# A change to a kernel

A Trainium2 kernel in Tile. Each change is traced through the code before it is run; then its result is given, and at the end why.

## The inputs

From the reference program:

~~~python
D_MODEL = 1024
BATCH = 1
SEQ = 2048
DEPTH = 2
CHUNK = 64
MIX_WIDTH = D_MODEL
ATT_HEADS = 8
ATT_HEAD_DIM = 64
ATT_WIDTH = ATT_HEADS * ATT_HEAD_DIM
LEFT_CHUNKS = 8
BAND = (LEFT_CHUNKS + 1) * CHUNK
REL_CLIP = 256
RET_HEADS = 4
RET_HEAD_DIM = 128
RET_WIDTH = RET_HEADS * RET_HEAD_DIM
SPLIT_WIDTHS = (ATT_WIDTH, ATT_WIDTH, ATT_WIDTH, ATT_WIDTH,
                RET_WIDTH, RET_WIDTH, RET_WIDTH, RET_WIDTH)
IN_WIDTH = sum(SPLIT_WIDTHS)
EPS = 1e-6
ROPE_BASE = 10000.0
NEG_INF = -1e30
kernel_name = "hybrid_chunked_attn_retention"
_drawn_inputs = setup_inputs
def setup_inputs(seed: int = 0) -> dict:
    key = jax.random.key(seed)
    kx, kg, ki, ko, kb, kf = jax.random.split(key, 6)
    x = jax.random.normal(kx, (BATCH, SEQ, D_MODEL), jnp.float32)
    positions = jnp.arange(SEQ, dtype=jnp.int32)
    norm_gain = 1.0 + 0.02 * jax.random.normal(kg, (DEPTH, D_MODEL), jnp.float32)
    w_in = jax.random.normal(ki, (DEPTH, D_MODEL, IN_WIDTH), jnp.float32) * D_MODEL ** -0.5
    w_out = jax.random.normal(ko, (DEPTH, MIX_WIDTH, D_MODEL), jnp.float32) * MIX_WIDTH ** -0.5
    rel_bias = 0.1 * jax.random.normal(kb, (DEPTH, ATT_HEADS, 2 * REL_CLIP + 1), jnp.float32)
    final_gain = 1.0 + 0.02 * jax.random.normal(kf, (D_MODEL,), jnp.float32)
    return {"x": x, "positions": positions, "norm_gain": norm_gain, "w_in": w_in,
            "w_out": w_out, "rel_bias": rel_bias, "final_gain": final_gain}
def setup_inputs(seed=0):
    import zlib
    import numpy as np
    out = dict(_drawn_inputs(seed))
    spreads = {}
    factors = {'rel_bias': 8.0, 'final_gain': 2.703}
    for name, (base, spread) in spreads.items():
        noise = np.random.default_rng([zlib.crc32(name.encode()), seed]).standard_normal(out[name].shape)
        drawn = base * np.exp(spread * noise) if base else spread * noise
        out[name] = __import__('jax').numpy.asarray(drawn.astype(out[name].dtype))
    for name, factor in factors.items():
        out[name] = (out[name] * factor).astype(out[name].dtype)
    return out
~~~

## The kernel

This version passes the check below.

~~~python
from contextlib import ExitStack
import concourse.bass as bass
import concourse.tile as tile
from concourse import mybir
from concourse.masks import make_identity
from concourse._compat import with_exitstack
F16 = mybir.dt.float16
BF16 = mybir.dt.bfloat16
F32 = mybir.dt.float32
I32 = mybir.dt.int32
AF = mybir.ActivationFunctionType
ALU = mybir.AluOpType
AX = mybir.AxisListType
PSUM = bass.MemoryType.PSUM
DRAM = bass.MemoryType.DRAM
P = 128
EPS = 1e-6
HALF_PI = 1.5707963267948966
RELW = 767
NEG = -1e20
LN_PSC = 10 * 0.6931471805599453
@with_exitstack
def hybrid_trunk(ctx: ExitStack, tc: tile.TileContext, x, pos, gain, gcol, w_in, w_out, rel, fgain,
                 invf, dmask, dcol, out):
    nc = tc.nc
    SEQ, D = x.shape
    DEPTH = w_in.shape[0]
    KT = D // P
    NT = SEQ // P
    NS = SEQ // 512
    NSW = 4
    act, dve, pool, pe, sp = nc.scalar, nc.vector, nc.gpsimd, nc.tensor, nc.sync
    cp = ctx.enter_context(tc.tile_pool(name="cp", bufs=1))
    b1 = ctx.enter_context(tc.tile_pool(name="b1", bufs=1))
    b2 = ctx.enter_context(tc.tile_pool(name="b2", bufs=2))
    b3 = ctx.enter_context(tc.tile_pool(name="b3", bufs=3))
    hp = ctx.enter_context(tc.tile_pool(name="hp", bufs=NS))
    w4 = ctx.enter_context(tc.tile_pool(name="w4", bufs=4))
    gp = ctx.enter_context(tc.tile_pool(name="gp", bufs=5))
    dp = ctx.enter_context(tc.tile_pool(name="dp", bufs=1, space=DRAM))
    psD = ctx.enter_context(tc.tile_pool(name="psD", bufs=2, space=PSUM))
    psS = ctx.enter_context(tc.tile_pool(name="psS", bufs=1, space=PSUM))
    psR = ctx.enter_context(tc.tile_pool(name="psR", bufs=4, space=PSUM))
    warm = cp.tile([P, 1], F32, tag="warm", name="warm")
    pool.memset(warm, 0.0)
    act.activation(warm, warm, AF.Exp)
    ones = cp.tile([P, 1], BF16, tag="ones", name="ones")
    pool.memset(ones, 1.0)
    ident = cp.tile([P, P], F32, tag="ident", name="ident")
    make_identity(nc, ident)
    mhalf = cp.tile([P, 1], F32, tag="mhalf", name="mhalf")
    pool.memset(mhalf, -0.5)
    invf_sb = cp.tile([P, 1], F32, tag="invf", name="invf_sb")
    gsb = cp.tile([P, DEPTH * KT], F32, tag="gsb", name="gsb")
    dcs = cp.tile([P, 12], F32, tag="dcs", name="dcs")
    y_d = [dp.tile([P, D], F32, tag=f"y_d{t}", name=f"y_d{t}") for t in range(NT)]
    x_d = [dp.tile([P, D], F32, tag=f"x_d{t}", name=f"x_d{t}") for t in range(NT)]
    tab_d = [dp.tile([2, P, 512], F32, tag=f"tab{n}", name=f"tab{n}") for n in range(NS)]
    TWO_PI = 6.283185307179586
    P1 = TWO_PI * 4096.0
    PA, PB, PC, PD = 25600.0, 134.0, 1.921875, 84.0 / 16384.0
    PE_ = P1 - PA - PB - PC - PD
    QA = 6.28125
    QB = round((TWO_PI - QA) * 2.0 ** 21) / 2.0 ** 21
    QC = TWO_PI - QA - QB
    MAGIC = 12582912.0
    PI_CL = 3.14159250259399414
    def tables(ns, wks):
        for n, wk in zip(ns, wks):
            ang, k, r, k2 = (wk[:, i, :] for i in range(4))
            pi = k2.bitcast(I32)
            for hf in range(2):
                o = n * 512 + hf * 256
                sp.dma_start(pi[hf * 64:(hf + 1) * 64, :], pos[None, o:o + 256].to_broadcast([64, 256]))
            def mulsub(dst, kk, c):
                dve.scalar_tensor_tensor(out=dst, in0=kk, scalar=-c, in1=dst, op0=ALU.mult, op1=ALU.add)
            def rnd(dst, src, mul):
                dve.tensor_scalar(dst, src, mul, MAGIC, op0=ALU.mult, op1=ALU.add)
                dve.tensor_scalar(dst, dst, -MAGIC, None, op0=ALU.add)
            dve.tensor_copy(ang, pi)
            dve.tensor_scalar(ang, ang, invf_sb[:, 0:1], None, op0=ALU.mult)
            rnd(k, ang, 1.0 / P1)
            for c in (PA, PB, PC):
                mulsub(ang, k, c)
            yield
            dve.tensor_scalar(k2, k, -(PD + PE_), None, op0=ALU.mult)
            dve.tensor_tensor(k2, k2, ang, op=ALU.add)
            rnd(k2, k2, 1.0 / TWO_PI)
            mulsub(ang, k2, QA)
            mulsub(ang, k, PD)
            yield
            mulsub(ang, k2, QB)
            mulsub(ang, k, PE_)
            mulsub(ang, k2, QC)
            yield
            dve.tensor_scalar(ang, ang, PI_CL, -PI_CL, op0=ALU.min, op1=ALU.max)
            dve.tensor_scalar(k, ang, HALF_PI, -TWO_PI, op0=ALU.is_gt, op1=ALU.mult)
            dve.tensor_tensor(k, k, ang, op=ALU.add)
            dve.tensor_scalar(k, k, HALF_PI, PI_CL, op0=ALU.add, op1=ALU.min)
            yield
        for wk in wks:
            ang, k, r, k2 = (wk[:, i, :] for i in range(4))
            act.activation(r, ang, AF.Sin)
            act.activation(k2, k, AF.Sin)
            dve.tensor_scalar(ang, r, -1.0, None, op0=ALU.mult)
        yield
        for n, wk in zip(ns, wks):
            ang, k, r, k2 = (wk[:, i, :] for i in range(4))
            for hf in range(2):
                sl = slice(hf * 64, hf * 64 + 64)
                cs = slice(hf * 256, hf * 256 + 256)
                sp.dma_start(tab_d[n][0, 0:64, cs], k2[sl, :])
                sp.dma_start(tab_d[n][0, 64:128, cs], k2[sl, :])
                sp.dma_start(tab_d[n][1, 0:64, cs], ang[sl, :])
                sp.dma_start(tab_d[n][1, 64:128, cs], r[sl, :])
            tab_done.add(n)
            yield
    class St:
        pass
    def pow2_scale(mx, lo, nm):
        e = b2.tile([P, 1], I32, tag="p2e", name=f"e{nm}")
        s = b2.tile([P, 1], I32, tag="p2s", name=f"s{nm}", bufs=8)
        i = b2.tile([P, 1], I32, tag="p2i", name=f"i{nm}", bufs=24)
        dve.tensor_scalar(mx, mx, lo, None, op0=ALU.max)
        dve.tensor_scalar(e, mx.bitcast(I32), 0x7F800000, None, op0=ALU.bitwise_and)
        dve.tensor_scalar(i, e, float(14 << 23), None, op0=ALU.subtract)
        dve.tensor_scalar(s, e, -1.0, float(268 << 23), op0=ALU.mult, op1=ALU.add)
        return s.bitcast(F32), i.bitcast(F32)
    def norm_scale(sq, nm, ig=None, k=14):
        e = b2.tile([P, 1], I32, tag="p2e", name=f"e{nm}")
        s = b2.tile([P, 1], I32, tag="p2s", name=f"s{nm}", bufs=8)
        i = b2.tile([P, 1], I32, tag="p2i", name=f"i{nm}", bufs=24)
        dve.tensor_scalar(e, sq.bitcast(I32), 24, 23, op0=ALU.logical_shift_right, op1=ALU.logical_shift_left)
        dve.tensor_scalar(s, e, -1.0, float((190 + k) << 23), op0=ALU.mult, op1=ALU.add)
        dve.tensor_scalar(i, e, float((64 - k) << 23), None, op0=ALU.add)
        if ig is not None:
            dve.tensor_tensor(i.bitcast(F32), i.bitcast(F32), ig, op=ALU.mult)
        return s.bitcast(F32), i.bitcast(F32)
    gains = {}
    def gain_load(l):
        g = gains[l]
        g.b = cp.tile([P, D], F32, tag="gb", name=f"gb{l}")
        sp.dma_start(g.b, gain[l:l + 1, :].to_broadcast([P, D]))
    def gain_scale(l):
        g = gains[l] = St()
        m = b2.tile([P, KT], F32, tag="gsq", name=f"gsq{l}")
        ss = b2.tile([P, 1], F32, tag="gss", name=f"gss{l}")
        gk = gsb[:, l * KT:(l + 1) * KT]
        dve.tensor_tensor_reduce(out=m, in0=gk, in1=gk, scale=1.0, scalar=0.0, op0=ALU.mult, op1=ALU.add, accum_out=ss)
        s_, i_ = norm_scale(allsum(lowp(ss, f"g{l}"), f"g{l}", 2.0 ** -60), f"g{l}", None, -1)
        g.i = b2.tile([P, 1], F32, tag="gi", name=f"gi{l}")
        g.m = b2.tile([P, 1], F32, tag="gm", name=f"gm{l}")
        g.e = b2.tile([P, 1], F32, tag="ge", name=f"ge{l}")
        dve.tensor_copy(g.i, i_)
        dve.scalar_tensor_tensor(out=g.m, in0=g.i, scalar=2.0 ** -20 / D, in1=g.i, op0=ALU.mult, op1=ALU.mult)
        dve.scalar_tensor_tensor(out=g.e, in0=g.i, scalar=2.0 ** -20 * EPS, in1=g.i, op0=ALU.mult, op1=ALU.mult)
    def mul_cols(tag, a, b, c, nm, bufs=4):
        t_ = b2.tile([P, 1], F32, tag=tag, name=f"{tag}{nm}", bufs=bufs)
        pool.tensor_scalar(t_, a, c, None, op0=ALU.mult)
        if b is not None:
            pool.tensor_tensor(t_, t_, b, op=ALU.mult)
        return t_
    hT = {}
    ring = {}
    def rms(xt, m, e, nm, junk, on_dve=False):
        ss = b2.tile([P, 1], F32, tag="ss", name=f"ss{nm}")
        if on_dve:
            dve.tensor_tensor_reduce(out=junk, in0=xt, in1=xt, scale=1.0, scalar=0.0, op0=ALU.mult, op1=ALU.add,
                                     accum_out=ss)
        else:
            act.activation(junk, xt, AF.Square, accum_out=ss)
        dve.tensor_scalar(ss, ss, m, e, op0=ALU.mult, op1=ALU.add)
        rs = b2.tile([P, 1], F32, tag="rs", name=f"rs{nm}")
        pool.tensor_tensor(rs, ss, mhalf, op=ALU.pow)
        return rs
    def norm(l, t, xt, sq_dve=False, mul_dve=False):
        n, a = divmod(t, 4)
        if a == 0:
            hT[l, n] = (hp.tile([P, KT, 512], F16, tag="hTh", name=f"hTh{l}_{n}"),
                        hp.tile([P, KT, 512], F16, tag="hTl", name=f"hTl{l}_{n}"))
        hh, hl = (h_[:, :, a * P:(a + 1) * P] for h_ in hT[l, n])
        nm = f"n{l}_{t}"
        rs = rms(xt if sq_dve else xt.rearrange("p (k c) -> p k c", c=P), gains[l].m, gains[l].e, nm,
                 psS.tile([P, D], F32, tag="S", name=f"pj{nm}") if sq_dve else hh, sq_dve)
        yield
        if mul_dve:
            dve.scalar_tensor_tensor(out=xt, in0=xt, scalar=rs[:, 0:1], in1=gains[l].b, op0=ALU.mult, op1=ALU.mult)
        else:
            act.activation(xt, xt, AF.Copy, scale=rs[:, 0:1])
            yield
            pool.tensor_tensor(xt, xt, gains[l].b, op=ALU.mult)
        yield
        transpose_split(xt, hh, hl, nm)
        yield
    def transpose_split(src, dh, dl, nm):
        for h in range(2):
            k0, k1 = h * KT // 2, (h + 1) * KT // 2
            pt = psR.tile([P, KT // 2, P], F32, tag="small", name=f"pt{nm}_{h}")
            for kt in range(k0, k1):
                pe.transpose(pt[:, kt - k0, :], src[:, kt * P:(kt + 1) * P], ident)
            act.activation(dh[:, k0:k1, :], pt, AF.Copy)
            dve.tensor_tensor(dl[:, k0:k1, :], pt, dh[:, k0:k1, :], op=ALU.subtract)
    TSEC = (0, 1, 4, 5)
    VSEC = (2, 6, 3, 7)
    def load_sec(src, nm, halves=False):
        v = src.rearrange("(k p) c -> p k c", p=P)
        if not halves:
            st = w4.tile([P, KT, P], F32, tag="w4", name=f"st{nm}")
            sp.dma_start(st, v)
            return [(st, 0, KT)]
        h = KT // 2
        st = [b2.tile([P, h, P], F32, tag=("rot2", "rot3")[i], name=f"st{nm}_{i}") for i in range(2)]
        for i in range(2):
            sp.dma_start(st[i], v[:, i * h:(i + 1) * h, :])
        return [(st[i], i * h, (i + 1) * h) for i in range(2)]
    keep = tc.keep_in_program_order
    def sumsq(sts, nm, dst):
        m1 = b2.tile([P, len(sts)], F32, tag="m1", name=f"m1{nm}", bufs=4)
        for i, (st, k0, k1) in enumerate(sts):
            act.activation(st if dst is None else dst[:, k0:k1, :], st, AF.Square, accum_out=m1[:, i:i + 1])
        if len(sts) == 2:
            dve.tensor_tensor(m1[:, 0:1], m1[:, 0:1], m1[:, 1:2], op=ALU.add)
        return m1[:, 0:1]
    def lowp(m1, nm):
        mb = b2.tile([P, 1], BF16, tag="mb", name=f"mb{nm}", bufs=4)
        dve.tensor_copy(mb, m1)
        return mb
    def allsum(mb, nm, lo=2.0 ** -60):
        ps = psR.tile([P, 512], F32, tag="small", name=f"ms{nm}")
        pe.matmul(ps[:, 0:1], ones.to_broadcast([P, P]), mb, start=True, stop=True)
        m2 = b2.tile([P, 1], F32, tag="m2", name=f"m2{nm}")
        dve.tensor_scalar(m2, ps[:, 0:1], lo, None, op0=ALU.max)
        return m2
    def convert(sts, dh, dl, s_, on_pool=False):
        for (st, k0, k1) in sts:
            act.activation(dh[:, k0:k1, :], st, AF.Copy, scale=s_[:, 0:1])
        yield
        for (st, k0, k1) in sts:
            if on_pool:
                pool.tensor_scalar(st, st, s_[:, 0:1], None, op0=ALU.mult)
                pool.tensor_tensor(dl[:, k0:k1, :], st, dh[:, k0:k1, :], op=ALU.subtract)
            else:
                dve.scalar_tensor_tensor(out=dl[:, k0:k1, :], in0=st, scalar=s_[:, 0:1], in1=dh[:, k0:k1, :],
                                         op0=ALU.mult, op1=ALU.subtract)
        yield
    class Grp:
        tdone = 0
        vdone = 0
    class Sections:
        def __init__(self, l, s, g, halves=False):
            g.msk = b2.tile([P, P], F32, tag="msk", name=f"msk{l}_{s}")
            sp.dma_start(g.msk, dmask[:, s, :])
            self.l, self.s, self.g, self.halves = l, s, g, halves
            self.nm = f"T{l}_{s}"
            self.sts, self.sq, self.iv, self.sv = [], [None] * 4, [None] * 4, [None] * 4
            g.h = b3.tile([P, 4, KT, P], F16, tag="wh", name=f"wh{self.nm}")
            g.l = b3.tile([P, 4, KT, P], F16, tag="wl", name=f"wl{self.nm}")
        def load(self, j):
            o = TSEC[j] * 512 + self.s * P
            self.sts.append(load_sec(w_in[self.l, :, o:o + P], f"{self.nm}{j}", self.halves))
        def square(self, j):
            nm = f"{self.nm}{j}"
            self.sq[j] = lowp(sumsq(self.sts[j], nm, self.g.h[:, j]), nm)
        def scale(self, j):
            nm = f"{self.nm}{j}"
            self.sv[j], self.iv[j] = norm_scale(allsum(self.sq[j], nm), nm, gains[self.l].i)
        def split(self, j):
            g, iv, nm = self.g, self.iv, self.nm
            yield from convert(self.sts[j], g.h[:, j], g.l[:, j], self.sv[j], (self.l, self.s, j) == (0, 0, 3))
            g.tdone = j + 1
            if j == 1:
                g.c = mul_cols("c", iv[0], iv[1], 2.0 ** 9, nm)
                g.nc = mul_cols("nc", g.c, None, -1.0, nm)
                g.ci = b2.tile([P, 1], F32, tag="ci", name=f"ci{nm}", bufs=4)
                dve.reciprocal(g.ci, g.c)
            if j == 2:
                g.urq = mul_cols("urq", iv[2], None, 2.0 ** -10, nm)
            if j == 3:
                g.urk = mul_cols("urk", iv[3], None, 2.0 ** -10, nm)
    def prep_T(l, s, g, halves=False):
        w = Sections(l, s, g, halves)
        w.load(0)
        yield
        for j in range(4):
            if j < 3:
                w.load(j + 1)
            yield
            w.square(j)
            yield
            yield
            yield
            w.scale(j)
            yield from w.split(j)
    def prep_V(l, s, g):
        nm = f"V{l}_{s}"
        g.vh = b3.tile([P, KT, 512], F16, tag="wh", name=f"wh{nm}")
        g.vl = b3.tile([P, KT, 512], F16, tag="wl", name=f"wl{nm}")
        c0 = s * P
        sts = []
        def ld(j):
            o = VSEC[j] * 512 + c0
            sts.append(load_sec(w_in[l, :, o:o + P], f"{nm}{j}"))
        def cv(j, s_):
            return convert(sts[j], g.vh[:, :, j * P:(j + 1) * P], g.vl[:, :, j * P:(j + 1) * P], s_)
        ld(0)
        ld(1)
        yield
        iv = [None] * 3
        for j in range(2):
            yield
            m1 = lowp(sumsq(sts[j], f"{nm}{j}", g.vh[:, :, j * P:(j + 1) * P]), f"{nm}{j}")
            yield
            yield
            yield
            m = allsum(m1, f"{nm}{j}")
            sv, iv[j] = norm_scale(m, f"{nm}{j}", gains[l].i)
            yield from cv(j, sv)
            ld(2 + j)
        yield
        m2 = sumsq(sts[2], f"{nm}2", g.vh[:, :, 2 * P:3 * P])
        yield
        yield
        m3 = sumsq(sts[3], f"{nm}3", g.vh[:, :, 3 * P:4 * P])
        dve.tensor_tensor(m2, m2, m3, op=ALU.add)
        m2 = lowp(m2, f"{nm}2")
        yield
        yield
        yield
        m = allsum(m2, f"{nm}2")
        sv, iv[2] = norm_scale(m, f"{nm}2", gains[l].i)
        g.urv = mul_cols("urv", iv[1], None, 2.0 ** -10, nm)
        g.ugh = mul_cols("ugh", iv[2], None, 2.0 ** -11, nm)
        g.ka = mul_cols("ka", iv[0], iv[2], 2.0 ** -5, nm)
        gk = mul_cols("gqk", iv[2], dcs[:, 4 + s:5 + s], 2.0 ** -11, nm)
        dve.tensor_tensor(gk, gk, gk, op=ALU.mult)
        dve.reciprocal(gk, gk)
        g.ra = mul_cols("ra", gk, dcs[:, 8 + s:9 + s], 1.0, nm)
        g.re = mul_cols("re", gk, None, EPS, nm)
        yield from cv(2, sv)
        yield from cv(3, sv)
        g.vdone = 4
    def prep_Omax(l, go):
        nm = f"O{l}"
        mm = b2.tile([P, 1], F32, tag="omax", name=f"omax{nm}")
        st = load_sec(w_out[l, :, 0:P], f"{nm}m0")
        for j in range(KT):
            yield
            m1 = sumsq(st, f"{nm}m{j}", None)
            if j + 1 < KT:
                st = load_sec(w_out[l, :, (j + 1) * P:(j + 2) * P], f"{nm}m{j + 1}")
            if j == 0:
                dve.tensor_copy(mm, m1)
            else:
                dve.tensor_tensor(mm, mm, m1, op=ALU.add)
        mm = lowp(mm, nm)
        yield
        yield
        m = allsum(mm, nm)
        sv, iv = norm_scale(m, nm)
        go.os = b2.tile([P, 1], F32, tag="o_s", name=f"o_s{l}")
        go.oi = b2.tile([P, 1], F32, tag="o_i", name=f"o_i{l}")
        dve.tensor_copy(go.os, sv)
        dve.tensor_copy(go.oi, iv)
        yield
    def prep_O(l, c, g, go):
        nm = f"O{l}_{c}"
        g.vh = b3.tile([P, KT, 512], F16, tag="wh", name=f"wh{nm}")
        g.vl = b3.tile([P, KT, 512], F16, tag="wl", name=f"wl{nm}")
        sts = [load_sec(w_out[l, :, c * 512:c * 512 + P], f"{nm}0")]
        yield
        for j in range(4):
            if j < 3:
                o = c * 512 + (j + 1) * P
                sts.append(load_sec(w_out[l, :, o:o + P], f"{nm}{j + 1}"))
            yield from convert(sts[j], g.vh[:, :, j * P:(j + 1) * P], g.vl[:, :, j * P:(j + 1) * P], go.os)
    toep = {}
    NH = 4 * 2 * DEPTH
    rel_d = dp.tile([NH, RELW + 1], F32, tag="rel_d", name="rel_d")
    def rel_reverse():
        c8 = (RELW + 1) // P
        rl = w4.tile([P, D], F32, tag="w4", name="rl")
        rt = b1.tile([P, c8, NH], F32, tag="dT", name="rt")
        anti = b1.tile([P, P], F32, tag="ktok", name="anti")
        pool.memset(rl[0:NH, 0:RELW + 1], 0.0)
        pool.memset(anti, 0.0)
        pool.affine_select(out=anti, in_=anti, compare_op=ALU.not_equal, fill=1.0, base=1 - P, pattern=[[1, P]],
                           channel_multiplier=1)
        sp.dma_start(rl[0:NH, 0:RELW], rel)
        yield
        ps = psR.tile([P, c8, NH], F32, tag="small", name="rlt")
        for c in range(c8):
            pe.transpose(ps[:, c, :], rl[0:NH, c * P:(c + 1) * P], ident[0:NH, 0:NH])
        dve.tensor_copy(rt, ps)
        yield
        pr = psS.tile([P, 8, P], F32, tag="S", name="rlr")
        for c in range(c8):
            pe.matmul(pr[0:NH, c8 - 1 - c, :], rt[:, c, :], anti, start=True, stop=True)
        dve.tensor_copy(rl[0:NH, 0:RELW + 1], pr[0:NH, 0:c8, :].rearrange("p c i -> p (c i)"))
        sp.dma_start(rel_d, rl[0:NH, 0:RELW + 1])
        yield
    def bias_scratch(l, s):
        for hh in range(2):
            h = 2 * s + hh
            d = dp.tile([P * RELW], F32, tag=f"toep{l}_{h}", name=f"toep{l}_{h}")
            sp.dma_start(d.rearrange("(p w) -> p w", w=RELW),
                         rel_d[l * 8 + h:l * 8 + h + 1, 1:RELW + 1].to_broadcast([P, RELW]))
            toep[l, h] = d
        yield
    def bias_tiles(l, s, g):
        g.bias = []
        for hh in range(2):
            h = 2 * s + hh
            bt = b3.tile([P, 640], F32, tag="bias", name=f"bias{l}_{h}")
            sp.dma_start(bt, toep[l, h][127:127 + P * (RELW - 1)].rearrange("(p w) -> p w", w=RELW - 1)[:, 0:640])
            pool.memset(bt[64:128, 0:64], NEG)
            pool.memset(bt[0:64, 576:640], NEG)
            pool.tensor_scalar(bt, bt, g.ci[:, 0:1], None, op0=ALU.mult)
            g.bias.append(bt)
            yield
    pipe = []
    def flow(k=0):
        if len(pipe) > k:
            pipe.pop(0)()
    deferred = []
    def later(k, fn):
        deferred.append([k, fn])
    def tick():
        due = []
        for d in deferred:
            d[0] -= 1
            if d[0] <= 0:
                due.append(d)
        for d in due:
            deferred.remove(d)
            d[1]()
    def dense_T(l, s, n, g, st):
        hh, hl = hT[l, n]
        nm = f"{l}_{s}_{n}"
        st.tabc = b1.tile([P, 512], F32, tag="tabc", name=f"tabc{nm}")
        st.tabs = b1.tile([P, 512], F32, tag="tabs", name=f"tabs{nm}")
        def tab_load():
            while n not in tab_done:
                pull(1)
            sp.dma_start(st.tabc, tab_d[n][0])
            sp.dma_start(st.tabs, tab_d[n][1])
        def evacuate(j, ps):
            if j == 0:
                st.q = b2.tile([P, 2, 2, 512], F16, tag="q", name=f"q{nm}")
                qq = b1.tile([P, 2, 512], F16, tag="qq", name=f"qq{nm}")
                act.activation(qq[:, 0, :], ps, AF.Copy, scale=2.0 ** -16)
                dve.scalar_tensor_tensor(out=qq[:, 1, :], in0=ps, scalar=2.0 ** -16, in1=qq[:, 0, :], op0=ALU.mult,
                                         op1=ALU.subtract)
                for hx in range(2):
                    for half in range(2):
                        sp.dma_start(st.q[half * 64:half * 64 + 64, hx], qq[hx * 64:hx * 64 + 64])
            elif j == 1:
                st.k = b3.tile([P, 2, 512], F16, tag="k", name=f"k{nm}")
                kk = b1.tile([P, 2, 512], F16, tag="qq", name=f"kk{nm}")
                kh, kl = kk[:, 0, :], kk[:, 1, :]
                act.activation(kh, ps, AF.Copy, scale=2.0 ** -16)
                dve.scalar_tensor_tensor(out=kl, in0=ps, scalar=2.0 ** -16, in1=kh, op0=ALU.mult, op1=ALU.subtract)
                sp.dma_start(st.k[0:64, 0, :], kh[0:64, :])
                sp.dma_start(st.k[64:128, 1, :], kh[64:128, :])
                sp.dma_start(st.k[64:128, 0, :], kl[0:64, :])
                sp.dma_start(st.k[0:64, 1, :], kl[64:128, :])
            else:
                if j == 2 and first:
                    tab_load()
                u = g.urq if j == 2 else g.urk
                rot = b2.tile([P, 512], F32, tag=f"rot{j}", name=f"rot{nm}_{j}")
                act.activation(rot, ps, AF.Copy, scale=u[:, 0:1])
                def swap(rot=rot, j=j):
                    swp = b1.tile([P, 512], F32, tag="swp", name=f"swp{nm}_{j}")
                    sp.dma_start(swp[0:64, :], rot[64:128, :])
                    sp.dma_start(swp[64:128, :], rot[0:64, :])
                    def turn():
                        pool.tensor_tensor(rot, rot, st.tabc, op=ALU.mult)
                        pool.tensor_tensor(swp, swp, st.tabs, op=ALU.mult)
                        pool.tensor_tensor(rot, rot, swp, op=ALU.add)
                    later(3, turn)
                if j == 2:
                    st.rq = rot
                    swap()
                else:
                    st.rk = rot
                    later(2, swap)
        first = (l, s, n) == (0, 0, 0)
        if first:
            ps = [psD.tile([P, 512], F32, tag="dense", name=f"dT{nm}_{j}") for j in range(2)]
            for (j, a) in ((0, 0), (0, 1), (1, 0), (1, 1), (0, 2), (1, 2), (0, 3), (1, 3)):
                cs = slice(a * P, (a + 1) * P)
                m = 0
                for (w_, h_) in ((g.h, hh), (g.h, hl), (g.l, hh)):
                    for kt in range(KT):
                        pe.matmul(ps[j][:, cs], w_[:, j, kt, :], h_[:, kt, cs], start=(m == 0), stop=(m == 23))
                        m += 1
                if a == 3:
                    evacuate(j, ps[j])
                yield
        for j in range(2 if first else 0, 4):
            if j == 2 and not first:
                tab_load()
            ps = psD.tile([P, 512], F32, tag="dense", name=f"dT{nm}_{j}")
            while g.tdone <= j:
                pull(1)
            m = 0
            for kt in range(KT):
                for (w_, h_) in ((g.h, hh), (g.h, hl), (g.l, hh)):
                    pe.matmul(ps, w_[:, j, kt, :], h_[:, kt, :], start=(m == 0), stop=(m == 23))
                    m += 1
                    if m in (8, 16):
                        yield
            evacuate(j, ps)
            yield
    def dense_V(l, s, n, g, st):
        hh, hl = hT[l, n]
        nm = f"{l}_{s}_{n}"
        st.v = b3.tile([P, 4, 2, 129], F16, tag="v", name=f"v{nm}")
        pool.memset(st.v[:, :, :, 64:65], 1.0)
        st.rv, st.g = [], []
        while g.vdone < 4:
            pull(1)
        for a in range(4):
            ps = psD.tile([P, 512], F32, tag="dense", name=f"dV{nm}_{a}")
            m = 0
            for kt in range(KT):
                for (w_, h_) in ((g.vh, hh), (g.vl, hh), (g.vh, hl)):
                    pe.matmul(ps, h_[:, kt, a * P:(a + 1) * P], w_[:, kt, :], start=(m == 0), stop=(m == 23))
                    m += 1
                    if m in (8, 16):
                        yield
            rv = gp.tile([P, P], F32, tag="rv", name=f"rv{nm}_{a}")
            gt = gp.tile([P, 256], F32, tag="gt", name=f"gt{nm}_{a}")
            pv_ = ps[:, 0:P].rearrange("p (h d) -> p h d", h=2)
            vh_ = st.v[:, a, :, 0:64]
            act.activation(vh_, pv_, AF.Copy, scale=2.0 ** -16)
            act.activation(gt, ps[:, 256:512], AF.Tanh, scale=g.ugh[:, 0:1])
            act.activation(rv, ps[:, P:256], AF.Copy, scale=g.urv[:, 0:1])
            dve.scalar_tensor_tensor(out=st.v[:, a, :, 65:129], in0=pv_, scalar=2.0 ** -16, in1=vh_,
                                     op0=ALU.mult, op1=ALU.subtract)
            dve.scalar_tensor_tensor(out=gt, in0=gt, scalar=1.0, in1=ps[:, 256:512], op0=ALU.add, op1=ALU.mult)
            st.rv.append(rv)
            st.g.append(gt)
            yield
    def attention(l, s, n, g, st, prev):
        units = []
        for a in range(4):
            for hx in range(2):
                units.append((a, hx))
        ya = {}
        def qk(a, hx):
            u = St()
            u.a, u.hx = a, hx
            u.nm = f"{l}_{s}_{n}_{a}_{hx}"
            u.nb = nb = min(5, 4 * n + a + 1)
            u.w = w = nb * P
            u.kts = [(st if t // 4 == n else prev, t % 4) for t in range(4 * n + a + 1 - nb, 4 * n + a + 1)]
            S = psS.tile([P, 1024], F32, tag="S", name=f"S{u.nm}")
            cs = slice(a * P, (a + 1) * P)
            cuts = sorted({0, nb} | {j for j in range(nb) if u.kts[j] == (st, 0) or j == 4})
            for j0, j1 in zip(cuts, cuts[1:]):
                q_, a_ = u.kts[j0]
                k_ = q_.k[:, hx, a_ * P:(a_ + j1 - j0) * P]
                o = S[:, j0 * P:j1 * P]
                pe.matmul(o, st.q[:, hx, 0, cs], k_, start=True, stop=False)
                pe.matmul(o, st.q[:, hx, 1, cs], k_, start=False, stop=True)
            v = b2.tile([P, 640], F32, tag="sc", name=f"sc{u.nm}")[:, 0:w]
            m = b2.tile([P, 1], F32, tag="mq", name=f"mq{u.nm}")
            dve.tensor_tensor_reduce(out=v, in0=S[:, 0:w], in1=g.bias[hx][:, 640 - w:640], scale=1.0, scalar=-3.0e38,
                                     op0=ALU.add, op1=ALU.max, accum_out=m)
            dve.tensor_scalar(m, m, g.nc[:, 0:1], LN_PSC, op0=ALU.mult, op1=ALU.add)
            act.activation(v, v, AF.Exp, bias=m[:, 0:1], scale=g.c[:, 0:1])
            pq = b2.tile([P, 1280], F16, tag="pq", name=f"pq{u.nm}")
            act.activation(pq[:, 0:w], v, AF.Copy)
            pool.tensor_tensor(pq[:, w:2 * w], v, pq[:, 0:w], op=ALU.subtract)
            u.p = b2.tile([P, 10, P], F16, tag="pT", name=f"pT{u.nm}")[:, 0:2 * nb, :]
            later(1, lambda: sp.dma_start_transpose(out=u.p, in_=pq[:, 0:2 * w]))
            return u
        def pv(u):
            t = 4 * n + u.a
            o = psR.tile([P, 512], F32, tag="small", name=f"o{u.nm}")
            for b, (q_, a_) in enumerate(u.kts):
                v_ = q_.v[:, a_, u.hx, :]
                pe.matmul(o[:, 0:65], u.p[:, b, :], v_[:, 0:65], start=(b == 0), stop=False)
                pe.matmul(o[:, 0:64], u.p[:, b, :], v_[:, 65:129], start=False, stop=False)
                pe.matmul(o[:, 0:65], u.p[:, u.nb + b, :], v_[:, 0:65], start=False, stop=(b == u.nb - 1))
            def out_():
                rl = b2.tile([P, 1], F32, tag="rl", name=f"rl{u.nm}")
                dve.reciprocal(rl, o[:, 64:65])
                dve.tensor_tensor(rl, rl, g.ka, op=ALU.mult)
                if u.hx == 0:
                    ya[u.a] = b2.tile([P, P], F32, tag="ya", name=f"ya{u.nm}")
                y = ya[u.a]
                vs = slice(u.hx * 64, u.hx * 64 + 64)
                dve.scalar_tensor_tensor(out=y[:, vs], in0=o[:, 0:64], scalar=rl[:, 0:1], in1=st.g[u.a][:, vs],
                                         op0=ALU.mult, op1=ALU.mult)
                if u.hx == 1:
                    sp.dma_start(y_d[t][:, s * P:(s + 1) * P], y)
            later(1, out_)
        ret = retention(l, s, n, g, st)
        for i, (a, hx) in enumerate(units):
            u = qk(a, hx)
            yield
            flow(1)
            if i % 2 == 1:
                next(ret, None)
            yield
            if i % 2 == 0:
                next(ret, None)
            pipe.append(lambda u=u: pv(u))
            yield
    def retention(l, s, n, g, st):
        for a in range(4):
            t = 4 * n + a
            nm = f"{l}_{s}_{t}"
            cs = slice(a * P, (a + 1) * P)
            last = t == NT - 1
            r1 = psR.tile([P, 512], F32, tag="small", name=f"r1{nm}")
            pe.matmul(r1[:, 0:P], st.rk[:, cs], st.rq[:, cs], start=True, stop=True)
            dT = b1.tile([P, P], F32, tag="dT", name=f"dT{nm}")
            if not last:
                pe.transpose(r1[:, P:2 * P], st.rk[:, cs], ident)
                kt_ = b1.tile([P, P], F32, tag="ktok", name=f"ktok{nm}")
                act.activation(kt_, r1[:, P:2 * P], AF.Copy, scale=dcs[:, s:s + 1])
            dve.tensor_tensor(dT, r1[:, 0:P], g.msk, op=ALU.mult)
            yield
            r2 = psR.tile([P, 512], F32, tag="small", name=f"r2{nm}")
            pe.matmul(r2[:, 0:P], dT, st.rv[a], start=True, stop=(t == 0))
            if t > 0:
                pe.matmul(r2[:, 0:P], st.rq[:, cs], ring["state"], start=False, stop=True)
            if not last:
                pe.matmul(r2[:, P:2 * P], kt_, st.rv[a], start=True, stop=True)
                ns = b2.tile([P, P], F32, tag="state", name=f"state{nm}")
                if t > 0:
                    dve.scalar_tensor_tensor(out=ns, in0=ring["state"], scalar=(1.0 - 2.0 ** (-5 - s)) ** P,
                                             in1=r2[:, P:2 * P], op0=ALU.mult, op1=ALU.add)
                else:
                    dve.tensor_copy(ns, r2[:, P:2 * P])
                ring["state"] = ns
            ss = b2.tile([P, 1], F32, tag="rss", name=f"rss{nm}")
            act.activation(r2[:, 2 * P:3 * P], r2[:, 0:P], AF.Square, accum_out=ss)
            dve.tensor_scalar(ss, ss, g.ra[:, 0:1], g.re[:, 0:1], op0=ALU.mult, op1=ALU.add)
            pool.tensor_tensor(ss, ss, mhalf, op=ALU.pow)
            def fin(t=t, a=a, r2=r2, ss=ss, nm=nm):
                y = b1.tile([P, P], F32, tag="yr", name=f"yr{nm}")
                dve.scalar_tensor_tensor(out=y, in0=r2[:, 0:P], scalar=ss[:, 0:1], in1=st.g[a][:, P:256],
                                         op0=ALU.mult, op1=ALU.mult)
                sp.dma_start(y_d[t][:, 512 + s * P:512 + (s + 1) * P], y)
            later(2, fin)
            yield
    def y_load(l, t):
        u = St()
        u.nm = f"y{l}_{t}"
        u.t = t
        u.y = w4.tile([P, D], F32, tag="w4", name=f"yy{u.nm}")
        sp.dma_start(u.y, y_d[t])
        return u
    def x_load(l, u):
        u.x = w4.tile([P, D], F32, tag="w4", name=f"xx{u.nm}")
        sp.dma_start(u.x, x[u.t * P:(u.t + 1) * P, :] if l == 0 else x_d[u.t])
    def y_scale(l, u, go):
        m = b2.tile([P, 1], F32, tag="ym", name=f"ym{u.nm}")
        if u.t < 6 or l + 1 == DEPTH:
            junk = b1.tile([P, D], F16, tag=("qq", "tabc")[u.t % 2], name=f"yj{u.nm}")
            act.activation(junk, u.y, AF.Square, accum_out=m)
            dve.tensor_scalar(m, m, 2.0 ** -100, None, op0=ALU.max)
            sy, iy = norm_scale(m, u.nm)
        else:
            dve.tensor_reduce(m, u.y, axis=AX.X, op=ALU.max, apply_absolute_value=True)
            sy, iy = pow2_scale(m, 2.0 ** -80, u.nm)
        act.activation(u.y, u.y, AF.Copy, scale=sy[:, 0:1])
        u.sc = b2.tile([P, 1], F32, tag="osc", name=f"osc{u.nm}", bufs=4)
        dve.tensor_tensor(u.sc, iy, go.oi, op=ALU.mult)
    def y_split(u):
        u.h = b1.tile([P, KT, P], F16, tag=("qq", "tabc")[u.t % 2], name=f"yh{u.nm}")
        u.lo = b1.tile([P, KT, P], F16, tag=("swp", "tabs")[u.t % 2], name=f"yl{u.nm}")
        transpose_split(u.y, u.h, u.lo, u.nm)
    def final(t, xt):
        junk = psS.tile([P, D], F32, tag="S", name=f"fj{t}")
        rs = rms(xt, 1.0 / D, EPS, f"f{t}", junk)
        yield
        yield
        keep(dve.scalar_tensor_tensor(out=xt, in0=xt, scalar=rs[:, 0:1], in1=ring["fg"], op0=ALU.mult, op1=ALU.mult))
        sp.dma_start(out[t * P:(t + 1) * P, :], xt)
        yield
        yield
    def final_half(t, xt, c):
        lo, hi = xt[:, 0:512], xt[:, 512:1024]
        junk = psS.tile([P, D], F32, tag="S", name=f"fj{t}_{c}")
        ss = b2.tile([P, 1], F32, tag="ss", name=f"ssf{t}_{c}")
        act.activation(junk[:, 0:512], (lo, hi)[c], AF.Square, accum_out=ss)
        if c == 0:
            dve.tensor_scalar(ss, ss, 1.0 / D, EPS, op0=ALU.mult, op1=ALU.add)
            ring["fss"] = ss
            pool.tensor_tensor(lo, lo, ring["fg"][:, 0:512], op=ALU.mult)
            return
        dve.scalar_tensor_tensor(out=ss, in0=ss, scalar=1.0 / D, in1=ring["fss"], op0=ALU.mult, op1=ALU.add)
        rs = b2.tile([P, 1], F32, tag="rs", name=f"rsf{t}")
        pool.tensor_tensor(rs, ss, mhalf, op=ALU.pow)
        dve.scalar_tensor_tensor(out=hi, in0=hi, scalar=rs[:, 0:1], in1=ring["fg"][:, 512:1024], op0=ALU.mult,
                                 op1=ALU.mult)
        act.activation(lo, lo, AF.Copy, scale=rs[:, 0:1])
        sp.dma_start(out[t * P:(t + 1) * P, :], xt)
    def wout_first(l, go, us):
        us.append(y_load(l, 0))
        x_load(l, us[0])
        us.append(y_load(l, 1))
        for _ in range(3):
            yield
        y_scale(l, us[0], go)
        yield
        yield
        y_split(us[0])
        y_scale(l, us[1], go)
        yield
    def wout(l, go, gc, us):
        pnorm = None
        for t in range(NT):
            u = us[t]
            for i in range(6):
                c = i // 3
                if ring["att_done"] and i % 3 == 1:
                    flow()
                if i in (1, 2, 3, 5) and pnorm is not None:
                    next(pnorm, None)
                if i == 1 and t + 1 < NT:
                    x_load(l, us[t + 1])
                if i == 3 and t + 1 < NT:
                    y_split(us[t + 1])
                    if t + 2 < NT:
                        us.append(y_load(l, t + 2))
                if i == 5 and t + 2 < NT:
                    y_scale(l, us[t + 2], go)
                if i % 3 == 0:
                    ps = psD.tile([P, 512], F32, tag="dense", name=f"dO{l}_{t}_{c}")
                for m in range(8 * (i % 3), 8 * (i % 3) + 8):
                    kt, w = divmod(m, 3)
                    h_, w_ = ((u.h, gc[c].vh), (u.h, gc[c].vl), (u.lo, gc[c].vh))[w]
                    pe.matmul(ps, h_[:, kt, :], w_[:, kt, :], start=(m == 0), stop=(m == 23))
                if i % 3 == 2:
                    xs = u.x[:, c * 512:(c + 1) * 512]
                    keep(dve.scalar_tensor_tensor(out=xs, in0=ps, scalar=u.sc[:, 0:1], in1=xs, op0=ALU.mult, op1=ALU.add))
                    if l + 1 == DEPTH and t + 1 == NT:
                        final_half(t, u.x, c)
                if i < 5:
                    yield
            if l + 1 < DEPTH:
                sp.dma_start(x_d[t], u.x)
                pnorm = norm(l + 1, t, u.x, False, t >= NT - 2)
            else:
                pnorm = final(t, u.x) if t + 1 < NT else None
            yield
        if pnorm is not None:
            for _ in pnorm:
                pass
        yield
    bg = []
    tab_done = set()
    def push(gen, steps):
        bg.append([gen, steps])
    def pull(k):
        for _ in range(k):
            while bg:
                try:
                    next(bg[0][0])
                    bg[0][1] -= 1
                    break
                except StopIteration:
                    bg.pop(0)
    def drain(gen):
        for _ in gen:
            pass
    groups = {}
    def grp(l, s):
        if (l, s) not in groups:
            groups[l, s] = Grp()
        return groups[l, s]
    def run(gen, att, thirds):
        left = thirds
        for _ in gen:
            tick()
            if att[0] is not None and next(att[0], att) is att:
                att[0] = None
            ring["att_done"] = att[0] is None
            todo = sum(max(b[1], 0) for b in bg)
            if todo == 0 and bg:
                todo = 1
            if bg:
                pull(min(-(-todo // max(left, 1)), todo))
            left -= 1
    def norms_from_input(ts):
        xt = {}
        def ld(t):
            if t in ts:
                xt[t] = w4.tile([P, D], F32, tag="w4", name=f"xin{t}")
                sp.dma_start(xt[t], x[t * P:(t + 1) * P, :])
        ld(ts[0])
        yield
        for t in ts:
            ld(t + 1)
            yield
            yield from norm(0, t, xt[t], False, True)
    xa = b3.tile([P, 2, D], F32, tag="wh", name="xa")
    xb = b3.tile([P, 2, D], F32, tag="wl", name="xb")
    xs0 = [xa[:, 0, :], xa[:, 1, :], xb[:, 0, :], xb[:, 1, :]]
    states = {}
    st0 = states[0, 0, 0] = St()
    g00 = grp(0, 0)
    W = Sections(0, 0, g00)
    def x_in(t):
        sp.dma_start(xs0[t], x[t * P:(t + 1) * P, :])
    def go_on(*gens):
        for g_ in gens:
            next(g_, None)
    x_in(0)
    sp.dma_start(gsb, gcol)
    W.load(0)
    gain_scale(0)
    gain_load(0)
    x_in(1)
    W.load(1)
    x_in(2)
    x_in(3)
    W.load(2)
    W.load(3)
    sp.dma_start(invf_sb, invf)
    sp.dma_start(dcs, dcol)
    nx = [norm(0, t, xs0[t], t == 2, True) for t in range(4)]
    hv = [W.split(j) for j in range(4)]
    go_on(nx[0])
    W.square(0)
    go_on(nx[0])
    W.scale(0)
    go_on(hv[0], nx[0], nx[1], hv[0])
    d0 = dense_T(0, 0, 0, g00, st0)
    go_on(d0, nx[1])
    W.square(1)
    go_on(nx[2])
    W.scale(1)
    go_on(nx[1], d0, nx[3], hv[1], nx[2], hv[1], hv[1])
    t0 = tables([0], [xs0[0].rearrange("p (k c) -> p k c", c=256)])
    W.square(2)
    go_on(d0, d0, nx[2], nx[3])
    W.scale(2)
    go_on(d0, d0, hv[2], hv[2], nx[3], hv[2])
    W.square(3)
    go_on(d0, d0)
    W.scale(3)
    go_on(hv[3], hv[3], hv[3])
    for l in range(1, DEPTH):
        gain_scale(l)
    push(t0, 6)
    push(rel_reverse(), 3)
    push(prep_V(0, 0, g00), 23)
    push(bias_scratch(0, 0), 1)
    push(bias_tiles(0, 0, g00), 2)
    att = [None]
    for l in range(DEPTH):
        gO = [Grp(), Grp()]
        go = Grp()
        for s in range(NSW):
            g = grp(l, s)
            for n in range(NS):
                first = (l, s, n) == (0, 0, 0)
                if not first:
                    st = St()
                    states[l, s, n] = st
                    dT = dense_T(l, s, n, g, st)
                else:
                    st, dT = st0, d0
                if n == 0 and not first:
                    push(bias_scratch(l, s), 1)
                    push(bias_tiles(l, s, g), 2)
                if (l, s) == (0, 0):
                    if n > 0:
                        push(tables([n], [xs0[n].rearrange("p (k c) -> p k c", c=256)]), 6)
                    if n + 1 < NS:
                        push(norms_from_input(range(4 * n + 4, 4 * n + 8)), 21)
                if n == min(1, NS - 1):
                    if s + 1 < NSW:
                        push(prep_T(l, s + 1, grp(l, s + 1)), 25)
                    else:
                        push(prep_O(l, 0, gO[0], go), 9)
                if n == NS - 1 and s == 1 and l + 1 < DEPTH:
                    gain_load(l + 1)
                if n == min(2, NS - 1) and s == 0:
                    push(prep_Omax(l, go), 11)
                run(dT, att, 13 if first else 15 if n == 0 else 16 if (l, s) == (0, 0) else 24)
                if n == NS - 1:
                    if s + 1 < NSW:
                        push(prep_V(l, s + 1, grp(l, s + 1)), 23)
                    else:
                        push(prep_O(l, 1, gO[1], go), 9)
                if n == NS - 1 and s == NSW - 1:
                    us = []
                    push(wout_first(l, go, us), 6)
                run(dense_V(l, s, n, g, st), att, 24 if n == NS - 1 and s < NSW - 1 else 12)
                if att[0] is not None:
                    drain(att[0])
                att = [attention(l, s, n, g, st, states.get((l, s, n - 1)))]
        pull(1000)
        if l + 1 == DEPTH:
            ring["fg"] = b3.tile([P, D], F32, tag="wh", name="fg")
            sp.dma_start(ring["fg"], fgain.to_broadcast([P, D]))
        wo = wout(l, go, gO, us)
        run((next(wo) for _ in range(30)), att, 30)
        if l + 1 < DEPTH:
            push(prep_T(l + 1, 0, grp(l + 1, 0), True), 21)
        run((next(wo) for _ in range(6 * NT - 30 - 6)), att, 6 * NT - 30 - 6)
        pull(1000)
        if l + 1 < DEPTH:
            pV = prep_V(l + 1, 0, grp(l + 1, 0))
            next(pV)
            push(pV, 22)
        run(wo, att, 15)
def _consts():
    import numpy as np
    i64 = np.arange(64, dtype=np.float32)
    lin = i64 * np.float32(1.0 / 63.0)
    lin[-1] = 1.0
    inv = np.float32(1.0) / (10000.0 ** lin.astype(np.float64)).astype(np.float32)
    invf = np.concatenate([inv, inv]).astype(np.float32)[:, None]
    g = 1.0 - 2.0 ** (-5.0 - np.arange(4, dtype=np.float64))
    sc = 128.0 ** -0.5
    j = np.arange(128)[:, None]
    i = np.arange(128)[None, :]
    dmask = np.zeros((128, 4, 128))
    dcol = np.zeros((128, 12))
    p = np.arange(128)
    for h in range(4):
        m = g[h] ** (np.abs(i - j) - (i + 1.0)) * sc
        dmask[:, h] = np.where(j // 64 <= i // 64, m, 0.0)
        dcol[:, h] = g[h] ** (127.0 - p) * sc
        dcol[:, 4 + h] = g[h] ** (p + 1.0)
        dcol[:, 8 + h] = g[h] ** (2.0 * (p + 1.0)) / 128.0
    return invf, dmask.astype(np.float32), dcol.astype(np.float32)
def arrays_of(inputs):
    import numpy as np
    x = np.ascontiguousarray(inputs["x"])
    a = {"x": x[0], "pos": np.ascontiguousarray(inputs["positions"])}
    a["gain"] = np.ascontiguousarray(inputs["norm_gain"])
    dep, d = a["gain"].shape
    a["gcol"] = np.ascontiguousarray(a["gain"].reshape(dep, d // 128, 128).transpose(2, 0, 1).reshape(128, -1))
    a["w_in"] = np.ascontiguousarray(inputs["w_in"])
    a["w_out"] = np.ascontiguousarray(inputs["w_out"])
    rb = np.asarray(inputs["rel_bias"]).reshape(dep * 8, 513)
    a["rel"] = np.ascontiguousarray(np.concatenate([rb[:, 129:], np.repeat(rb[:, 512:], 383, axis=1)], axis=1))
    a["fgain"] = np.ascontiguousarray(inputs["final_gain"]).reshape(1, -1)
    a["invf"], a["dmask"], a["dcol"] = _consts()
    return a
def kernel(**inputs):
    import numpy as _np
    import concourse.bacc as _bacc
    import concourse.tile as _tile
    from concourse import mybir as _mybir
    from concourse.bass_utils import run_bass_kernel_spmd as _run
    nc = _bacc.Bacc("TRN2", target_bir_lowering=False, num_devices=1)
    arrays, args = {}, []
    for name, a in arrays_of(inputs).items():
        arrays[f"in_{name}_dram"] = a
        args.append(nc.dram_tensor(f"in_{name}_dram", a.shape, _mybir.dt.from_np(a.dtype), kind="ExternalInput").ap())
    shape = arrays["in_x_dram"].shape
    args.append(nc.dram_tensor("out_0_dram", shape, _mybir.dt.from_np(_np.dtype("float32")), kind="ExternalOutput").ap())
    with _tile.TileContext(nc) as tc:
        hybrid_trunk(tc, *args)
    r = _run(nc, [arrays], core_ids=[0])
    return r.results[0]["out_0_dram"][None]
~~~

## The check

Each version is built for the chip and then run in the instruction-level simulator with its race detector on. The run must end, and the outputs must be finite and agree with the reference within bounds. A version can fail by a data race, a semaphore race, a deadlock, NaN or inf, wrong values, a read of memory that it has not written, or a refusal by the build. The simulator fills memory that was never written with NaN and refuses most reads of bytes that still belong to an earlier tile. Tile gives a tile its slot at its first write; tiles of one tag take their slots in the order in which the code first writes them, while other ready work may be reordered; a deadlock over slots is found when the kernel is built.

## Change 1, to the kernel above

~~~diff
--- before.py
+++ after.py
@@ -30,6 +30,8 @@
     NS = SEQ // 512
     NSW = 4
     act, dve, pool, pe, sp = nc.scalar, nc.vector, nc.gpsimd, nc.tensor, nc.sync
+    E = mybir.EngineType
+    ctx.enter_context(tc.manual_schedule(engines={E.PE, E.Activation, E.DVE, E.Pool, E.SP}))
     cp = ctx.enter_context(tc.tile_pool(name="cp", bufs=1))
     b1 = ctx.enter_context(tc.tile_pool(name="b1", bufs=1))
     b2 = ctx.enter_context(tc.tile_pool(name="b2", bufs=2))
@@ -213,7 +215,7 @@
         for i in range(2):
             sp.dma_start(st[i], v[:, i * h:(i + 1) * h, :])
         return [(st[i], i * h, (i + 1) * h) for i in range(2)]
-    keep = tc.keep_in_program_order
+    keep = lambda i: i
     def sumsq(sts, nm, dst):
         m1 = b2.tile([P, len(sts)], F32, tag="m1", name=f"m1{nm}", bufs=4)
         for i, (st, k0, k1) in enumerate(sts):
~~~

### Trace

1. The diff, hunk by hunk.
 - Hunk 1 adds `E` and enters `tc.manual_schedule(engines={E.PE, E.Activation, E.DVE, E.Pool, E.SP})` before any pool opens. It covers all five queues and every tag. No shape, index or `bufs` changes.
 - Hunk 2 turns `keep` into the identity. It is called in `final` and `wout`.

2. Meaning of hunk 1. By its name and its engine set, and with hunk 2 dropping the program-order marks as redundant, each named queue keeps traced order. What follows rests on that reading. Ready work can then no longer pass a stalled instruction on the same engine. The skill's architecture overview says each engine has its own instruction stream and that engines meet only through semaphores. Order across engines is therefore still made by dependencies.

3. Hunk 2. Do the two `keep` calls lose an order? Both mark a DVE `scalar_tensor_tensor`, and DVE is in the set, so their order is the traced one. Closed.

4. New hazard: a first write that waits for a slot whose last user is traced later on the same queue. First, w4 (4 slots) in `wout` of the last layer. At t=1, i=1, `x_load` writes x2 on SP. `final(0)` issues its `out` DMA on SP only at i=3. Is a slot free? Live tiles are x0, x1 and y2. y1 was last read by `y_split(us[1])` at t=0, i=3. That is three live of four, and slots come from a free pool, so x2 gets one. At i=3, y2 has been split before y3 is loaded. Closed.

5. `prep_T(1,0)` beside `wout`, tags rot2/rot3 (2 slots). Pulls come one per step from t=5, i=0. load 0 falls at i=0, load 1 at i=1, square 0 at i=2, convert 0 at i=5 and at i=0 of t=6, and load 2 at i=1 of t=6. Tile 2 follows the last read of tile 0. Closed.

6. swp (1 slot). `evacuate(2)` swaps at step k and `turn` runs at tick k+2. The j=3 swap runs at k+4, so reader precedes next writer. Closed.

7. wh and wl in `b3` (3 slots each). First writes in traced order:
 - wh: `xa`, `g00.h`, `g00.vh`, then `h` of group (0,1).
 - wl: `xb`, `g00.l`, `g00.vl`, then `l` of group (0,1).
 The fourth of each needs one of the first three released.

8. When is each released? `xs0` is `xa[:,0]`, `xa[:,1]`, `xb[:,0]`, `xb[:,1]`. `push(tables([n], [xs0[n].rearrange(...)]), 6)` runs for n=1,2,3. So `xa` ends with tables(1), while `xb` is used by tables(2) and tables(3). `g00.l` is read by `dense_T(0,0,n)` up to n=3. `g00.vl` is read by `dense_V(0,0,n)` up to n=3.

9. Order in `bg`. `pull` always advances `bg[0]` and pops it only at its end, so the list is first in, first out. At n=1 the pushes are tables(1), norms 8 to 11, then `prep_T(0,1)` because `n == min(1, NS - 1)`. At n=2 come tables(2), norms 12 to 15 and `prep_Omax`. At n=3 comes tables(3). Does anything lift tables(2) over `prep_T(0,1)`? `tab_load` for n=2 does `while n not in tab_done: pull(1)`, which finishes `prep_T(0,1)` first. Nothing does.

10. The wh side. `h` of (0,1) is first written by ACT Square in `square(0)`. tables(1) precedes it in `bg`, so `xa` can be free. Closed.

11. The wl side. `l` of (0,1) is first written in `convert`. `on_pool` is `(self.l, self.s, j) == (0, 0, 3)`, false for s=1, so the writer is `dve.scalar_tensor_tensor(out=dl[:, k0:k1, :], ...)` on DVE. Three wl tiles are live: `xb`, `g00.l` and `g00.vl`. `prep_V(0,0)` had filled the last before this point. This DVE instruction waits for a release.

12. Can one release come first? `xb` needs `dve.tensor_copy(ang, pi)` and the rest of tables(2) and (3), all traced behind the waiting instruction on DVE. `g00.l` needs the matmuls of `dense_T(0,0,3)`. Those follow dense work at n=2 whose PSUM tiles in psD (2 slots) are drained partly by DVE (`qq[:, 1, :]`, `kl`), also behind it. `g00.vl` needs `dense_V(0,0,3)`, later still. Every route returns to the blocked DVE queue. When DVE may reorder, the tables work can pass the stalled convert; it is not a write of tag wl's next tile, so first-write order allows it.

13. Weighing. Steps 3 to 6 and 10 close. Steps 11 and 12 form a cycle independent of timing, at the j=0 convert of `prep_T(0,1)`. Slot cycles are found while building, before any value could be wrong. The forecast is a deadlock over the wl slots reported at build. The remaining doubt is the unseen behaviour of `manual_schedule`.

Verdict before the run: it deadlocks (chance of passing: 6 in 100).

### Result

The version deadlocked.

~~~text
DeadlockException: Deadlock detected!
Tile wlT0_1_1287 (needed by I-1346, InstTensorScalarPtr from kernel.py::245) is waiting for a slot of tag 'wl' of pool 'b3' (bufs=3); all of that tag's slots are held by wlT0_0_146, wlV0_0_658, xb_142.
If the tiles on a line above must be live at the same time, raise bufs= for their tag or give some of them another tag.
  line 966, in kernel: with _tile.TileContext(nc) as tc:
~~~

## Trying a fix

Steps 11 and 12: the DVE convert at wlT0_1 needs xb_142, wlT0_0 or wlV0_0, and `manual_schedule` keeps every release behind it. This repair traces last readers first. The same slip: `bias` hx=1 before unit 6, and `gt` a=3 before unit 5's `out_`.

~~~diff
--- before.py
+++ after.py
@@ -599,5 +599,5 @@
                 if u.hx == 1:
                     sp.dma_start(y_d[t][:, s * P:(s + 1) * P], y)
-            later(1, out_)
+            out_()
         ret = retention(l, s, n, g, st)
         for i, (a, hx) in enumerate(units):
@@ -873,8 +873,8 @@
                 if n == 0 and not first:
                     push(bias_scratch(l, s), 1)
-                    push(bias_tiles(l, s, g), 2)
                 if (l, s) == (0, 0):
-                    if n > 0:
-                        push(tables([n], [xs0[n].rearrange("p (k c) -> p k c", c=256)]), 6)
+                    if n == 1:
+                        for tn in range(1, NS):
+                            push(tables([tn], [xs0[tn].rearrange("p (k c) -> p k c", c=256)]), 6)
                     if n + 1 < NS:
                         push(norms_from_input(range(4 * n + 4, 4 * n + 8)), 21)
@@ -900,4 +900,6 @@
                 if att[0] is not None:
                     drain(att[0])
+                if n == 0 and not first:
+                    drain(bias_tiles(l, s, g))
                 att = [attention(l, s, n, g, st, states.get((l, s, n - 1)))]
         pull(1000)
~~~

All tables work on `xb` now precedes `prep_T(0, 1)`, so the wl slot is released by earlier instructions. Bias tiles follow the drained attention, and `out_` of unit 5 precedes the last Tanh into `gt`. No tile grows. The pacing of background work changes at n=1, where 18 table steps stand before the norms. Slot waits on later-traced matmuls remain at `pT`, `qq`, `tabc` and V1_0; they seem free of cycles, but a miscounted one could still deadlock. Chance of passing: 66 in 100.

The patched version passed the check.

The run confirms that the patched version builds and agrees with the reference; it was not run on a chip. The tables hunk cures the fault: the same work is traced sooner on unchanged queues. The `bias_tiles` and `out_()` hunks were not tested alone, so neither is proven necessary. Given up are the overlap of the next group's bias tiles with the old attention and the tick between `pv` and `out_`.

## Why change 1 failed

Under fixed order a tile's first write holds its queue until a slot is free, so at least one holder's last use must be able to finish without anything queued behind that write. `tc.manual_schedule` with `E.DVE` in its set brings the fixed order; that reading rests on the call and the change in outcome. Before the change, ready table work could be issued ahead of the stalled convert.

On a chip. The build stops while the instructions are being ordered, so no program exists and nothing reaches a chip.

The trace in hindsight. Steps 9, 11 and 12 decided it. Step 2 rested on a guess about `manual_schedule`; the result supports it for DVE.

The trace left out tags `bias` (3 slots) and `gt` (5 slots). For `bias`, `bias_tiles` of the next group needs a fourth tile by an SP DMA while the old group's last attention still reads its two. For `gt`, the last Tanh of `dense_V` needs the tile that unit 5's `out_` reads, and `later(1, out_)` put that read behind it. The patched version moves both. Whether either would fail alone was not run.

To carry over. When a change fixes queues to traced order, list the first writes of each tag and check that, when the slots are full, some holder's last use can finish without waiting, directly or through other queues, on anything queued behind the next first write. A last use traced before that write on unblocked queues is one way; one traced later on another queue is also safe when nothing it needs stands behind the write, as with the transposes into `pT`, which wait for matmuls traced later on PE. Include scratch views borrowed from another tag's tile, work queued in a first-in, first-out background list, and readers put off by a deferral.
